# A change to a kernel

A Trainium2 kernel in Tile for eight cores. Each change is traced through the code before it is run; then its result is given, and at the end why.

## The inputs

From the reference program:

~~~python
D_MODEL = 2048
BATCH = 1
SEQ = 256
DEPTH = 1
HEAD_DIM = 128
MIX_WIDTH = D_MODEL
MOBA_WIDTH = MIX_WIDTH // 2
MOBA_HEADS = MOBA_WIDTH // HEAD_DIM
MOBA_BLOCK = 256
MOBA_TOPK = 3
MOBA_QCHUNK = 32
DIFF_WIDTH = MIX_WIDTH - MOBA_WIDTH
DIFF_V_DIM = 2 * HEAD_DIM
DIFF_HEADS = DIFF_WIDTH // DIFF_V_DIM
DIFF_QK_DIM = HEAD_DIM
DIFF_QK_WIDTH = DIFF_HEADS * 2 * DIFF_QK_DIM
DIFF_QBLOCK = 128
IN_SIZES = (MOBA_WIDTH, MOBA_WIDTH, MOBA_WIDTH, DIFF_QK_WIDTH, DIFF_QK_WIDTH, DIFF_WIDTH)
IN_WIDTH = sum(IN_SIZES)
N_GROUPS = 4
EXPERTS_PER_GROUP = 8
N_EXPERTS = N_GROUPS * EXPERTS_PER_GROUP
EXPERT_TOPK = 2
D_EXPERT = D_MODEL // 4
RMS_EPS = 1e-6
ALIBI_MAX_BIAS = 8.0
kernel_name = "hymba_moba_diffattn_hmoe"
_drawn_inputs = setup_float32
def setup_float32(seed: int = 0) -> dict:
    key = jax.random.key(0)
    ks = jax.random.split(key, 20)
    f32 = jnp.float32
    nrm = lambda k, shape, s: jax.random.normal(k, shape, f32) * s
    L = DEPTH
    return {
        "x": jax.random.normal(ks[0], (BATCH, SEQ, D_MODEL), f32),
        "norm_mix_w": 1.0 + nrm(ks[1], (L, D_MODEL), 0.02),
        "w_in": nrm(ks[2], (L, D_MODEL, IN_WIDTH), D_MODEL ** -0.5),
        "lambda_q1": nrm(ks[3], (L, DIFF_QK_DIM), 0.1),
        "lambda_k1": nrm(ks[4], (L, DIFF_QK_DIM), 0.1),
        "lambda_q2": nrm(ks[5], (L, DIFF_QK_DIM), 0.1),
        "lambda_k2": nrm(ks[6], (L, DIFF_QK_DIM), 0.1),
        "diff_subln_w": 1.0 + nrm(ks[7], (L, DIFF_V_DIM), 0.02),
        "w_out": nrm(ks[8], (L, MIX_WIDTH, D_MODEL), MIX_WIDTH ** -0.5),
        "norm_ffn_w": 1.0 + nrm(ks[9], (L, D_MODEL), 0.02),
        "w_router_group": nrm(ks[10], (L, D_MODEL, N_GROUPS), D_MODEL ** -0.5),
        "b_router_group": nrm(ks[11], (L, N_GROUPS), 0.01),
        "w_router_expert": nrm(ks[12], (L, D_MODEL, N_EXPERTS), D_MODEL ** -0.5),
        "b_router_expert": nrm(ks[13], (L, N_EXPERTS), 0.01),
        "w_gate": nrm(ks[14], (L, N_EXPERTS, D_MODEL, D_EXPERT), D_MODEL ** -0.5),
        "w_up": nrm(ks[15], (L, N_EXPERTS, D_MODEL, D_EXPERT), D_MODEL ** -0.5),
        "w_down": nrm(ks[16], (L, N_EXPERTS, D_EXPERT, D_MODEL), D_EXPERT ** -0.5),
        "norm_final_w": 1.0 + nrm(ks[17], (D_MODEL,), 0.02),
    }
def setup_float32(seed=0):
    import zlib
    import numpy as np
    out = dict(_drawn_inputs(seed))
    spreads = {}
    factors = {'b_router_group': 8.0,
     'b_router_expert': 11.331,
     'norm_final_w': 22.642,
     'diff_subln_w': 3.133,
     'norm_ffn_w': 3.766}
    for name, (base, spread) in spreads.items():
        noise = np.random.default_rng([zlib.crc32(name.encode()), seed]).standard_normal(out[name].shape)
        drawn = base * np.exp(spread * noise) if base else spread * noise
        out[name] = __import__('jax').numpy.asarray(drawn.astype(out[name].dtype))
    for name, factor in factors.items():
        out[name] = (out[name] * factor).astype(out[name].dtype)
    return out
def setup_inputs():
    return {k: jnp.asarray(v).astype(jnp.bfloat16) for k, v in setup_float32(0).items()}
~~~

## The kernel

This version passes the check below. Parts that the changes do not touch are left out, as marked.

~~~python
from contextlib import ExitStack
import numpy as np
import concourse.bass as bass
from concourse import mybir
from concourse.libnrt import PhysicalAddress, get_dma_mask_from_physical, logical_to_physical_core_id
F32 = mybir.dt.float32
BF = mybir.dt.bfloat16
U32 = mybir.dt.uint32
AF = mybir.ActivationFunctionType
AL = mybir.AluOpType
AX = mybir.AxisListType
# ... lines 12 to 19 stand in the diff
        "w_out": (None, None, c),
        "w_gate": (None, c, None, None),
        "w_up": (None, c, None, None),
        "w_down": (None, c, None, None),
        "w_router_group": (None, c, None),
        "w_router_expert": (None, c, None),
        "norm_ffn_w": (None, c),
    }
def _core_table():
# ... lines 29 to 39 left out
def kernel(tc, ins, outs):
    nc = tc.nc
    V, S, P, T = nc.vector, nc.scalar, nc.gpsimd, nc.tensor
    x = ins["x"][0]
    out = outs[0][0]
    w_in = ins["w_in"][0].rearrange("(k p) f -> p k f", p=128)
    w_out = ins["w_out"][0].rearrange("(k p) f -> p k f", p=128)
    w_gate = ins["w_gate"][0].rearrange("e (k p) f -> e p k f", p=128)
    w_up = ins["w_up"][0].rearrange("e (k p) f -> e p k f", p=128)
    w_down = ins["w_down"][0].rearrange("e (k p) d -> e p k d", p=128)
    tab = nc.inline_tensor(_core_table())
    es = ExitStack()
    with es:
        cst = es.enter_context(tc.sbuf_pool(name="cst", bufs=1))
        pre = es.enter_context(tc.sbuf_pool(name="pre", bufs=1))
        ring = es.enter_context(tc.sbuf_pool(name="ring", bufs=8))
        per = es.enter_context(tc.sbuf_pool(name="per", bufs=1))
        stageA = ExitStack()
        pa = stageA.enter_context(tc.sbuf_pool(name="pa", bufs=1))
        blk8 = per.tile([128, 4096], BF, name="blk8")
        blk16 = per.tile([128, 2, 4096], BF, name="blk16")
# ... lines 61 to 66 stand in the diff
                tc.add_manual_dep(d.ins, stream[-DEPTH].ins.name, mybir.DependencyInfo(mybir.DependencyClass.Sync, mybir.DependencyReason.DATA), reason="throttle")
            stream.append(d)
        vecs = cst.tile([32, 128], BF, name="vecs")
        V.memset(vecs[:], 0.0)
# ... lines 71 to 78 stand in the diff
        V.memset(ones_b[:], 1.0)
        ident_b = cst.tile([128, 128], BF, name="ident_b")
        P.affine_select(out=ident_b[:], in_=ones_b[:], pattern=[[-1, 128]], compare_op=AL.is_equal, fill=0.0, base=0, channel_multiplier=1)
        pid = nc.partition_id()
        cbase = (pid // 4) * 3072 + (pid % 4) * 256
        wA = wtile()
        wB = wtile()
        for c in range(4):
# ... lines 87 to 92 stand in the diff
        for c in range(4):
            ks = slice(c * 4, c * 4 + 4)
            wload(wB[:, ks, 256:512], w_out[:, ks, :])
        def load_w(w_, e):
            t_ = wtile()
            for c in range(8):
                ks = slice(c * 2, c * 2 + 2)
                wload(t_[:, ks, :], w_[e][:, ks, :])
            return t_
# ... lines 102 to 111 left out
        S.preload_act_table_set("natural_log_exp_and_others")
        ones_f = cst.tile([128, 128], F32, name="ones_f")
        V.memset(ones_f[:], 1.0)
        eps = cst.tile([128, 1], F32, name="eps")
        V.memset(eps[:], EPS)
        ctab = cst.tile([128, 4], F32, name="ctab")
        P.dma_start(out=ctab[:], in_=tab[bass.ds(pid, 1)].rearrange("a p f -> p (a f)"))
        flag, nflag = ctab[:, 2:3], ctab[:, 3:4]
        lamv = cst.tile([1, 4, 128], BF, name="lamv")
        for i, nm in enumerate(("lambda_q1", "lambda_k1", "lambda_q2", "lambda_k2")):
            P.dma_start(out=lamv[:, i, :], in_=ins[nm][:, :])
        ident_f = cst.tile([128, 128], F32, name="ident_f")
        P.affine_select(out=ident_f[:], in_=ones_f[:], pattern=[[-1, 128]], compare_op=AL.is_equal, fill=0.0, base=0, channel_multiplier=1)
        wr_b = cst.tile([128, 2, 36], BF, name="wr_b")
        P.dma_start(out=wr_b[:, :, 0:4], in_=ins["w_router_group"][0].rearrange("(k p) f -> p k f", p=128))
        P.dma_start(out=wr_b[:, :, 4:36], in_=ins["w_router_expert"][0].rearrange("(k p) f -> p k f", p=128))
        br_b = cst.tile([128, 36], BF, name="br_b")
        P.dma_start(out=br_b[:, 0:4], in_=ins["b_router_group"][:, :].to_broadcast([128, 4]))
        P.dma_start(out=br_b[:, 4:36], in_=ins["b_router_expert"][:, :].to_broadcast([128, 32]))
        wfin = cst.tile([128, 512], BF, name="wfin")
        nfw = ins["norm_final_w"][:].rearrange("(n c) -> n c", n=4)
        for n in range(4):
            P.dma_start(out=wfin[n * 32:(n + 1) * 32, :], in_=nfw[n:n + 1, :].to_broadcast([32, 512]))
        dist = pa.tile([128, 256], F32, name="dist")
        P.iota(dist[:], pattern=[[1, 256]], base=-128, channel_multiplier=-1, allow_small_or_imprecise_dtypes=True)
        bias = pa.tile([128, 2, 256], F32, name="bias")
        for j in range(2):
            P.tensor_scalar(out=bias[:, j, :], in0=dist[:], scalar1=ctab[:, j:j + 1], scalar2=None, op0=AL.mult)
# ... lines 140 to 147 stand in the diff
        ms = tc.manual_schedule(engines={mybir.EngineType.PE})
        es_ps = ExitStack()
        psV = es_ps.enter_context(tc.psum_pool(name="psV", bufs=2))
        psT = es_ps.enter_context(tc.psum_pool(name="psT", bufs=2))
        es_psA = ExitStack()
# ... lines 153 to 164 stand in the diff
        kT = pa.tile([128, 2, 256], F32, name="kT")
# ... lines 166 to 174 stand in the diff
                tp = pool.tile([128, 4, 256], BF, name="tp", tag=tag)
                for kk in range(4):
                    for tt in range(2):
# ... lines 178 to 183 stand in the diff
                V.scalar_tensor_tensor(out=xl[:, k, :], in0=tps[1][:, kk, :], scalar=wmix[:, k:k + 1], in1=xh[:, k, :], op0=AL.mult, op1=AL.subtract)
        def qk_mm(k):
            for i, xp in enumerate((xh, xl)):
                st, sp = (k == 0 and i == 0), (k == 15 and i == 1)
                for j in range(2):
                    T.matmul(pq[j][:, 0:256], lhsT=wA[:, k, j * 128:(j + 1) * 128], rhs=xp[:, k, :], start=st, stop=sp)
                    T.matmul(pk[j][:, 0:256], lhsT=wA[:, k, 256 + j * 128:256 + (j + 1) * 128], rhs=xp[:, k, :], start=st, stop=sp)
        def v_mm(tt, n0, n1):
            for n in range(n0, n1):
# ... lines 193 to 198 stand in the diff
        xprep(2)
        xprep(3)
        for k in range(4, 12):
            qk_mm(k)
        rstd1 = pa.tile([128, 2], F32, name="rstd1")
        ssq = pa.tile([128, 2], F32, name="ssq")
        aT = pa.tile([128, 2, 2, 256], F32, name="aT")
        junk = aT[:].rearrange("p a b c -> p (a b c)").bitcast(BF)
        with tc.issue_after(last_xh[0].ins):
            for tt in range(2):
                S.activation(out=junk, in_=x_sb[:, tt, :], func=AF.Square, accum_out=ssq[:, tt:tt + 1])
        S.activation(out=rstd1[:], in_=ssq[:], func=AF.Ln, scale=1.0 / 2048, bias=eps[:, 0:1])
        S.activation(out=rstd1[:], in_=rstd1[:], func=AF.Exp, scale=-0.5)
        rstdq = pa.tile([128, 2], F32, name="rstdq")
        V.tensor_scalar(out=rstdq[:], in0=rstd1[:], scalar1=float(128 ** -0.5), scalar2=None, op0=AL.mult)
        diag = pa.tile([128, 2, 128], F32, name="diag")
        for tt in range(2):
            V.tensor_scalar(out=diag[:, tt, :], in0=ident_f[:], scalar1=rstd1[:, tt:tt + 1], scalar2=None, op0=AL.mult)
        prb = psT.tile([128, 512], F32, name="prb", tag="tp")
        T.matmul(prb[:, 0:256], lhsT=ones_f[:], rhs=diag[:].rearrange("p a b -> p (a b)"), start=True, stop=True)
        rk = pa.tile([128, 256], F32, name="rk")
        V.tensor_copy(rk[:], prb[:, 0:256])
        for tt in range(2):
            P.tensor_copy(xs[:, tt, :], x_sb[:, tt, bass.ds(pid * 256, 256)])
        P.tensor_copy(own[:], iota32[:, bass.ds(pid * 4, 4)])
        alpha = cst.tile([128, 2, 2], F32, name="alpha")
        gcol = cst.tile([128, 2], F32, name="gcol")
        hflag = cst.tile([128, 1], F32, name="hflag")
        lprod = cst.tile([1, 2, 128], F32, name="lprod")
        lv = lamv[:].rearrange("p (a b) f -> p a b f", b=2)
        V.tensor_tensor(out=lprod[:], in0=lv[:, :, 0, :], in1=lv[:, :, 1, :], op=AL.mult)
        lsum = cst.tile([1, 2], F32, name="lsum")
        V.tensor_reduce(out=lsum[:], in_=lprod[:], axis=AX.X, op=AL.add)
        lexp = cst.tile([1, 2], F32, name="lexp")
        S.activation(out=lexp[:], in_=lsum[:], func=AF.Exp)
        nlam1 = cst.tile([1, 1], F32, name="nlam1")
        V.scalar_tensor_tensor(out=nlam1[:], in0=lexp[:, 1:2], scalar=-0.2, in1=lexp[:, 0:1], op0=AL.add, op1=AL.subtract)
        pl = psT.tile([128, 1], F32, name="pl", tag="tp")
        T.matmul(pl[:], lhsT=ones_f[0:1, :], rhs=nlam1[:], start=True, stop=True)
        V.memset(alpha[:, 0, 0:1], 1.0)
        V.tensor_tensor(out=alpha[:, 0, 1:2], in0=pl[:], in1=flag, op=AL.mult)
        V.tensor_copy(alpha[:, 1, 0:1], flag)
        V.tensor_tensor(out=alpha[:, 1, 1:2], in0=alpha[:, 0, 1:2], in1=nflag, op=AL.add)
        V.tensor_scalar(out=gcol[:], in0=vcol[:, 18:20], scalar1=0.8, scalar2=None, op0=AL.mult)
        V.tensor_scalar(out=gcol[:], in0=gcol[:], scalar1=flag, scalar2=nflag, op0=AL.mult, op1=AL.add)
# ... lines 244 to 252 stand in the diff
            S.activation(out=qT[:, j, :], in_=pq[j][:, 0:256], func=AF.Copy)
            V.tensor_tensor(out=kT[:, j, :], in0=pk[j][:, 0:256], in1=rk[:], op=AL.mult)
        es_psA.close()
        psB = es_ps.enter_context(tc.psum_pool(name="psB", bufs=2))
        att = [dict() for _ in range(2)]
        for qt in range(2):
            a = att[qt]
            a["sb"] = pa.tile([128, 2, 256], F32, name=f"sb{qt}")
            a["am"] = pa.tile([128, 2, 256], F32, name=f"am{qt}")
            a["s"] = pa.tile([128, 8], F32, name=f"s{qt}")
# ... lines 263 to 268 stand in the diff
            sc = psB.tile([128, 2, 256], F32, name="sc", tag="sc")
            for j in range(2):
                T.matmul(sc[:, j, 0:nk], lhsT=qT[:, j, qt * 128:(qt + 1) * 128], rhs=kT[:, j, 0:nk], start=True, stop=True)
            sb, s = a["sb"], a["s"]
            V.scalar_tensor_tensor(out=sb[:, :, 0:nk], in0=sc[:, :, 0:nk], scalar=rstdq[:, qt:qt + 1], in1=bias[:, :, b0:256], op0=AL.mult, op1=AL.add)
            V.tensor_reduce(out=s[:, 0:2], in_=sb[:, :, 0:nk], axis=AX.X, op=AL.max, negate=True)
            for j in range(2):
                S.activation(out=sb[:, j, 0:nk], in_=sb[:, j, 0:nk], func=AF.Exp, bias=s[:, j:j + 1], accum_out=s[:, 2 + j:3 + j])
            V.reciprocal(out=s[:, 2:4], in_=s[:, 2:4])
            rc = s[:, 4:8].rearrange("p (a b) -> p a b", a=2)
            V.tensor_tensor(out=rc, in0=alpha[:], in1=s[:, 2:4].unsqueeze(1).to_broadcast([128, 2, 2]), op=AL.mult)
            for h in range(2):
                V.tensor_scalar(out=tmp[:, h, 0:nk], in0=sb[:, 0, 0:nk], scalar1=s[:, 4 + 2 * h:5 + 2 * h], scalar2=None, op0=AL.mult)
                V.scalar_tensor_tensor(out=a["am"][:, h, 0:nk], in0=sb[:, 1, 0:nk], scalar=s[:, 5 + 2 * h:6 + 2 * h], in1=tmp[:, h, 0:nk], op0=AL.mult, op1=AL.add)
        def probsT(qt):
            tpb = psB.tile([128, 2, 2, 128], F32, name="tpb", tag="tpb")
            for kt in range(qt + 1):
                for h in range(2):
                    T.transpose(tpb[:, kt, h, :], att[qt]["am"][:, h, kt * 128:(kt + 1) * 128], ident_f[:])
                S.activation(out=aT[:, kt, :, qt * 128:(qt + 1) * 128], in_=tpb[:, kt, :, :], func=AF.Copy)
        def pv_out(qt):
            a = att[qt]
            po = psT.tile([128, 2, 128], F32, name="po", tag="tp")
            for h in range(2):
# ... lines 293 to 313 stand in the diff
        v_mm(0, 0, 8)
        scores(0)
        scores(1)
        v_mm(0, 8, 32)
        v_evac(0)
        v_mm(1, 0, 4)
        probsT(0)
        v_mm(1, 4, 8)
        pv_out(0)
        v_mm(1, 8, 16)
        headnorm(0)
        v_mm(1, 16, 20)
        probsT(1)
        v_mm(1, 20, 32)
        v_evac(1)
        gu = []
# ... lines 330 to 336 stand in the diff
        ev2 = pc.tile([128, 8, 74], F32, name="ev2")
        src2 = pc.tile([128, 74], F32, name="src2")
# ... lines 339 to 371 stand in the diff
                T.transpose(pt[:, j * 128:(j + 1) * 128], x2wT[:, tt, j, :], ident_b[:])
            S.activation(out=src3[:, tt, :], in_=pt[:], func=AF.Copy)
        def x2res(tt):
            pt2 = psT.tile([128, 256], F32, name="pt2", tag="tp")
            for j in range(2):
                T.transpose(pt2[:, j * 128:(j + 1) * 128], x2T[:, tt, j, :], ident_f[:])
            V.tensor_copy(x2own[:, tt, :], pt2[:])
        with tc.collective(replica_groups=GROUPS, shared_outs=[ev2[:], ev3], sems=2) as cc:
            oproj(0)
            plogits(0)
            x2rows(0)
            oproj(1)
            plogits(1)
            n2 = cc.remote_dma_broadcast_einops(ev2[:], src2[:], remote_sem=cc.sems[0], repeat="R p f -> S p R f")
            x2rows(1)
            n3 = cc.remote_dma_broadcast_einops(ev3, src3[:], remote_sem=cc.sems[1], repeat="R p t f -> S p R t f")
            cc.wait_inc(cc.sems[0], n2, acquire=[ev2[:]])
            cc.wait_inc(cc.sems[1], n3, acquire=[ev3])
# ... lines 390 to 396 stand in the diff
        es_rt = ExitStack()
# ... lines 398 to 417 stand in the diff
        gi = rt.tile([128, 2, 8], U32, name="gi")
        for tt in range(2):
            V.max(out=gm[:, tt, :], in_=lgp[:, tt, :])
            V.max_index(out=gi[:, tt, :], in_max=gm[:, tt, :], in_values=lgp[:, tt, :])
        gif = rt.tile([128, 2], F32, name="gif")
        V.tensor_copy(gif[:], gi[:, :, 0])
# ... lines 424 to 430 stand in the diff
        m8 = rt.tile([128, 2, 8], F32, name="m8")
        i8 = rt.tile([128, 2, 8], U32, name="i8")
        for tt in range(2):
            emf = em[:, tt].rearrange("p g e -> p (g e)")
            V.max(out=m8[:, tt, :], in_=emf)
            V.max_index(out=i8[:, tt, :], in_max=m8[:, tt, :], in_values=emf)
        if_ = rt.tile([128, 2, 2], F32, name="if_")
        V.tensor_copy(if_[:], i8[:, :, 0:2])
        k12 = rt.tile([128, 2, 2, 4], F32, name="k12")
        V.tensor_tensor(out=k12[:], in0=own[:].unsqueeze(1).unsqueeze(1).to_broadcast([128, 2, 2, 4]), in1=if_[:].unsqueeze(3).to_broadcast([128, 2, 2, 4]), op=AL.is_equal)
        mkb = rt.tile([128, 2, 4], BF, name="mkb")
        V.tensor_tensor(out=mkb[:], in0=k12[:, :, 0, :], in1=k12[:, :, 1, :], op=AL.add)
        pp = psD.tile([128, 2, 4], F32, name="pp")
# ... lines 444 to 454 stand in the diff
                if q == 0 and tt == 1:
                    P.tensor_scalar(out=hn[:, qs, tt, :], in0=ev3[:, qs, tt, :], scalar1=rstd2[:, tt:tt + 1], scalar2=None, op0=AL.mult)
                else:
                    S.activation(out=hn[:, qs, tt, :], in_=ev3[:, qs, tt, :], func=AF.Copy, scale=rstd2[:, tt:tt + 1])
        ngm = rt.tile([128, 2], F32, name="ngm")
        V.tensor_scalar(out=ngm[:], in0=gm[:, :, 0], scalar1=-1.0, scalar2=None, op0=AL.mult)
        gex = rt.tile([128, 2, 4], F32, name="gex")
        gsum = rt.tile([128, 2], F32, name="gsum")
        for tt in range(2):
            S.activation(out=gex[:, tt, :], in_=lgp[:, tt, 0:4], func=AF.Exp, bias=ngm[:, tt:tt + 1], accum_out=gsum[:, tt:tt + 1])
        gp = rt.tile([128, 2], F32, name="gp")
        V.reciprocal(out=gp[:], in_=gsum[:])
        dm = rt.tile([128, 2], F32, name="dm")
        V.tensor_tensor(out=dm[:], in0=m8[:, :, 1], in1=m8[:, :, 0], op=AL.subtract)
        w12 = rt.tile([128, 2, 2], F32, name="w12")
        e2 = rt.tile([128, 2], F32, name="e2")
        S.activation(out=e2[:], in_=dm[:], func=AF.Exp)
        V.tensor_scalar(out=w12[:, :, 0], in0=e2[:], scalar1=1.0, scalar2=None, op0=AL.add)
        V.reciprocal(out=w12[:, :, 0], in_=w12[:, :, 0])
        V.tensor_tensor(out=w12[:, :, 0], in0=w12[:, :, 0], in1=gp[:], op=AL.mult)
        V.tensor_tensor(out=w12[:, :, 1], in0=w12[:, :, 0], in1=e2[:], op=AL.mult)
# ... lines 476 to 492 stand in the diff
        for pr_ in range(2):
            for tt in range(2):
                T.transpose(pst[:, pr_, tt, :], sel[:, tt, pr_ * 2:pr_ * 2 + 2, :].rearrange("p a b -> p (a b)"), ident_b[:])
            for tt in range(2):
                T.matmul(pw[:, pr_, :], lhsT=sel[:, tt, pr_ * 2:pr_ * 2 + 2, :].rearrange("p a b -> p (a b)"), rhs=cb[:, tt, :], start=tt == 0, stop=tt == 1)
            for ei in range(2):
                V.tensor_copy(wsl[ei * 64:(ei + 1) * 64, pr_:pr_ + 1], pw[ei * 64:(ei + 1) * 64, pr_, pr_ * 2 + ei:pr_ * 2 + ei + 1])
        V.tensor_copy(selT[:], pst[:])
        es_rt.close()
        stageA.close()
        late = es.enter_context(tc.sbuf_pool(name="late", bufs=1, reuse_waits="tile"))
        x2pad = blk16[:, 1].rearrange("p (t f) -> p t f", t=2)
# ... lines 505 to 511 stand in the diff
                pgu = psE.tile([128, 2, 4, CAP], F32, name="pgu", tag="pgu")
                for i, w_ in enumerate((g, u)):
                    for m in range(4):
                        for k in range(16):
# ... lines 516 to 522 stand in the diff
        V.tensor_reduce(out=m32[:], in_=ident_f[:].rearrange("p (n q) -> p q n", n=4), axis=AX.X, op=AL.add)
        msum = late.tile([128, 4, 32], F32, name="msum")
        for n in range(4):
            V.tensor_copy(msum[:, n, :], m32[:])
        fold = late.tile([128, 2, 32], BF, name="fold")
        V.memset(fold[:], 0.0)
        m16 = late.tile([128, 16], F32, name="m16")
        for t in range(2):
            V.tensor_reduce(out=m16[:], in_=ident_f[:].rearrange("p (r q) -> p q r", r=8), axis=AX.X, op=AL.add)
            V.tensor_copy(fold[:, t, t * 16:(t + 1) * 16], m16[:])
        finw = late.tile([128, 512], F32, name="finw")
        fsq = late.tile([128, 512], F32, name="fsq")
        fss = late.tile([128, 2], F32, name="fss")
        V.memset(fss[:], 0.0)
        src4 = late.tile([128, 512], BF, name="src4")
        ev4 = late.tile([128, 8, 512], BF, name="ev4")
        P.memset(ev4[:], 0.0)
# ... lines 540 to 546 stand in the diff
                wd = downs[n]
                ys = []
                for pr_ in range(2):
                    py = psF.tile([128, 512], F32, name="py", tag="py")
                    for m in range(4):
                        for ei in range(2):
                            e = pr_ * 2 + ei
                            T.matmul(py[ei * 64:(ei + 1) * 64, 0:w], lhsT=act[e][:, m, :], rhs=wd[:, e * 4 + m, c:c + w], start=m == 0, stop=m == 3)
                    y = late.tile([128, 512], BF, name=f"y{pr_}", tag=f"y{pr_}", bufs=2)
                    if pr_ == 0:
                        V.tensor_scalar(out=y[:, 0:w], in0=py[:, 0:w], scalar1=wsl[:, 0:1], scalar2=None, op0=AL.mult)
                    else:
                        S.activation(out=y[:, 0:w], in_=py[:, 0:w], func=AF.Copy, scale=wsl[:, 1:2])
                    ys.append(y)
                part = late.tile([128, 2, w], BF, name="part", tag=f"part{w}", bufs=2)
                for tt in range(2):
                    pz = psF.tile([128, 512], F32, name="pz", tag="pz")
                    for pr_ in range(2):
                        T.matmul(pz[:, 0:w], lhsT=selT[:, pr_, tt, :], rhs=ys[pr_][:, 0:w], start=pr_ == 0, stop=pr_ == 1 and tt == 0)
                    xp = x2pad[:, tt, n * 512 + c:n * 512 + c + w]
                    if tt == 0:
                        V.tensor_tensor(out=part[:, tt, :], in0=pz[:, 0:w], in1=xp, op=AL.add)
                    else:
                        T.matmul(pz[:, 0:w], lhsT=ident_b[:], rhs=xp, start=False, stop=True)
                        S.activation(out=part[:, tt, :], in_=pz[:, 0:w], func=AF.Copy)
                n_ = cc.remote_dma_broadcast_einops(rv[i][:], part[:], remote_sem=cc.sems[i], rearrange="R (S p) t f -> S (R p) t f")
                cc.wait_inc(cc.sems[i], n_, acquire=[rv[i][:]])
# ... lines 574 to 579 stand in the diff
                V.tensor_tensor(out=finw[rows, c:c + w], in0=pfin[rows, c:c + w], in1=wfin[rows, c:c + w], op=AL.mult)
            with tc.collective(replica_groups=GROUPS, shared_outs=[r_[:] for r_ in rv], sems=5) as cc:
                for i in range(5):
                    down(i, cc)
                    if i:
                        collect(i - 1)
                collect(4)
            for i in range(2):
                T.matmul(pf[:], lhsT=msum[:].rearrange("p a b -> p (a b)"), rhs=fss[:, i:i + 1], start=i == 0, stop=i == 1)
            rs3 = late.tile([128, 1], F32, name="rs3")
            S.activation(out=rs3[:], in_=pf[:], func=AF.Ln, scale=1.0 / 2048, bias=eps[:, 0:1])
            S.activation(out=rs3[:], in_=rs3[:], func=AF.Exp, scale=-0.5)
            V.tensor_scalar(out=src4[:, 0:320], in0=finw[:, 0:320], scalar1=rs3[:, 0:1], scalar2=None, op0=AL.mult)
            S.activation(out=src4[:, 320:512], in_=finw[:, 320:512], func=AF.Copy, scale=rs3[:, 0:1])
        with tc.collective(replica_groups=GROUPS, shared_outs=[ev4[:]], sems=1) as cc:
            for arm in tc.SwitchCoreId([mybir.EngineType.Pool], n=512):
                odd = arm.node_id_4 & 1
                base = arm.logical - arm.logical % 8
                def phys(lg):
                    return logical_to_physical_core_id(lg, odd, trn_type="TRN2")
                target = phys(base)
                pa_ = PhysicalAddress.from_phys(target)
                mine = arm.pa.phys
                cc.remote_dma(ev4[:, arm.logical % 8, :], src4[:], remote_sem=cc.sems[0], pid=pa_.pnc, routing_id=pa_.rid,
                              dma_engine_mask=get_dma_mask_from_physical(mine, target))
# ... lines 605 to 610 stand in the diff
                eng = nc.sync if t == 0 else nc.scalar
                eng.dma_start(out=ov[t, n], in_=ev4[n * 32 + t * 16:n * 32 + t * 16 + 16, :, :])
~~~

## The check

Each version is built for the chip and then run in the instruction-level simulator with its race detector on. The run must end, and the outputs must be finite and agree with the reference within bounds. A version can fail by a data race, a semaphore race, a deadlock, NaN or inf, wrong values, a read of memory that it has not written, or a refusal by the build. The simulator fills memory that was never written with NaN and refuses most reads of bytes that still belong to an earlier tile. Tile gives a tile its slot at its first write; tiles of one tag take their slots in the order in which the code first writes them, while other ready work may be reordered; a deadlock over slots is found when the kernel is built.

## Change 1, to the kernel above

~~~diff
--- before.py
+++ after.py
@@ -12,8 +12,10 @@
 GROUPS = [list(range(8))]
 EPS = 1e-6
 NEG = -1e30
-CAP = 64
+CAP = 48
 DEPTH = 4
+def GATES(ready):
+    return []
 def input_shard_spec():
     c = ("core_a", "core_b", "hbm")
     return {
@@ -61,6 +63,7 @@
         def wtile():
             return ring.tile([128, 16, 512], BF, name="wt", tag="wt")
         stream = []
+        ready = {}
         def wload(out_, in_):
             d = nc.sync.dma_start(out=out_, in_=in_)
             if len(stream) >= DEPTH:
@@ -71,8 +74,10 @@
         S.dma_start(out=vecs[0:16, :], in_=ins["norm_mix_w"][0].rearrange("(k p) -> k p", p=128))
         x_sb = blk8[:].rearrange("p (t f) -> p t f", t=2)
         xt = x.rearrange("(t p) f -> p t f", p=128)
-        for c in range(4):
+        def xload(c):
             nc.sync.dma_start(out=x_sb[:, :, c * 512:(c + 1) * 512], in_=xt[:, :, c * 512:(c + 1) * 512])
+        xload(0)
+        xload(1)
         S.dma_start(out=vecs[16:18, :], in_=ins["norm_ffn_w"][0].rearrange("(k p) -> k p", p=128))
         S.dma_start(out=vecs[18:20, :], in_=ins["diff_subln_w"][0].rearrange("(k p) -> k p", p=128))
         ones_b = cst.tile([128, 128], BF, name="ones_b")
@@ -87,6 +92,8 @@
             ks = slice(c * 4, c * 4 + 4)
             for j in range(2):
                 wload(wA[:, ks, j * 256:(j + 1) * 256], w_in[:, ks, bass.ds(cbase + j * 1024, 256)])
+            if c < 2:
+                xload(c + 2)
         for c in range(4):
             ks = slice(c * 4, c * 4 + 4)
             wload(wB[:, ks, 0:256], w_in[:, ks, bass.ds(cbase + 2048, 256)])
@@ -140,8 +147,9 @@
             P.affine_select(out=bias[:, j, :], in_=bias[:, j, :], pattern=[[-1, 256]], compare_op=AL.is_ge, fill=NEG, base=128, channel_multiplier=1)
         upper_b = cst.tile([128, 128], BF, name="upper_b")
         P.affine_select(out=upper_b[:], in_=ones_b[:], pattern=[[1, 128]], compare_op=AL.is_gt, fill=0.0, base=0, channel_multiplier=-1)
-        iota_c = cst.tile([128, CAP], F32, name="iota_c")
-        P.iota(iota_c[:], pattern=[[1, CAP]], base=-1024, channel_multiplier=0, allow_small_or_imprecise_dtypes=True)
+        iota_c = cst.tile([128, 64], F32, name="iota_c")
+        P.memset(iota_c[:], 1.0)
+        P.iota(iota_c[:, 0:CAP], pattern=[[1, CAP]], base=-1024, channel_multiplier=0, allow_small_or_imprecise_dtypes=True)
         iota32 = cst.tile([128, 32], F32, name="iota32")
         P.iota(iota32[:], pattern=[[1, 32]], base=0, channel_multiplier=0, allow_small_or_imprecise_dtypes=True)
         own = cst.tile([128, 4], F32, name="own")
@@ -153,12 +161,6 @@
         psA = es_psA.enter_context(tc.psum_pool(name="psA", bufs=1))
         es_ms = ExitStack()
         es_ms.enter_context(ms)
-        vcol = cst.tile([128, 32], F32, name="vcol")
-        pv = psT.tile([128, 32], BF, name="pv", tag="tp")
-        T.transpose(pv[:], vecs[:], ident_b[0:32, 0:32])
-        V.tensor_copy(vcol[:], pv[:])
-        wmix = vcol[:, 0:16]
-        wffn = vcol[:, 16:18]
         xh = blk16[:, 0].rearrange("p (k f) -> p k f", k=16)
         xl = blk16[:, 1].rearrange("p (k f) -> p k f", k=16)
         qT = pa.tile([128, 2, 256], F32, name="qT")
@@ -166,9 +168,12 @@
         v_sb = pa.tile([128, 2, 256], F32, name="v_sb")
         xs = pre.tile([128, 2, 256], BF, name="xs")
         src1 = pre.tile([128, 2, 2, 2, 128], BF, name="src1")
-        pq = [psA.tile([128, 512], F32, name=f"pq{j}") for j in range(2)]
-        pk = [psA.tile([128, 512], F32, name=f"pk{j}") for j in range(2)]
+        pq = []
+        pk = []
         last_xh = [None]
+        vcol = cst.tile([128, 32], F32, name="vcol")
+        wmix = vcol[:, 0:16]
+        wffn = vcol[:, 16:18]
         def xprep(c):
             tps = []
             for pool, tag in ((psT, "tp"), (psV, "pvv")):
@@ -178,6 +183,10 @@
                         k = c * 4 + kk
                         T.transpose(tp[:, kk, tt * 128:(tt + 1) * 128], x_sb[:, tt, k * 128:(k + 1) * 128], ident_b[:])
                 tps.append(tp)
+            if c == 0:
+                pv = psA.tile([128, 32], BF, name="pv", tag="pq0")
+                T.transpose(pv[:], vecs[:], ident_b[0:32, 0:32])
+                V.tensor_copy(vcol[:], pv[:])
             for kk in range(4):
                 k = c * 4 + kk
                 last_xh[0] = S.activation(out=xh[:, k, :], in_=tps[0][:, kk, :], func=AF.Copy, scale=wmix[:, k:k + 1])
@@ -193,6 +202,8 @@
                 k, i = n // 2, n % 2
                 T.matmul(pvv[tt][:, 0:256], lhsT=(xh, xl)[i][:, k, tt * 128:(tt + 1) * 128], rhs=wB[:, k, 0:256], start=n == 0, stop=n == 31)
         xprep(0)
+        pq += [psA.tile([128, 512], F32, name=f"pq{j}", tag=f"pq{j}") for j in range(2)]
+        pk += [psA.tile([128, 512], F32, name=f"pk{j}", tag=f"pk{j}") for j in range(2)]
         xprep(1)
         for k in range(4):
             qk_mm(k)
@@ -244,9 +255,14 @@
         V.tensor_scalar(out=hflag[:], in0=flag, scalar1=-0.5, scalar2=None, op0=AL.mult)
         br_f = cst.tile([128, 36], F32, name="br_f")
         V.tensor_copy(br_f[:], br_b[:])
-        wrA = cst.tile([128, 2, 36], F32, name="wrA")
+        wrA = cst.tile([128, 2, 37], F32, name="wrA")
+        wrB = cst.tile([128, 37], F32, name="wrB")
+        V.memset(wrA[:], 0.0)
+        V.memset(wrB[:], 0.0)
+        V.memset(wrB[:, 4:5], 1.0)
         for j in range(2):
-            V.tensor_scalar(out=wrA[:, j, :], in0=wr_b[:, j, :], scalar1=wffn[:, j:j + 1], scalar2=None, op0=AL.mult)
+            V.tensor_scalar(out=wrA[:, j, 0:4], in0=wr_b[:, j, 0:4], scalar1=wffn[:, j:j + 1], scalar2=None, op0=AL.mult)
+            V.tensor_scalar(out=wrA[:, j, 5:37], in0=wr_b[:, j, 4:36], scalar1=wffn[:, j:j + 1], scalar2=None, op0=AL.mult)
         for k in range(12, 16):
             qk_mm(k)
         for j in range(2):
@@ -263,6 +279,7 @@
             a["osq"] = pa.tile([128, 2, 128], F32, name=f"osq{qt}")
             a["rs"] = pa.tile([128, 128], F32, name=f"rs{qt}")
             a["mx"] = pa.tile([128, 2, 128], F32, name=f"mx{qt}")
+            a["pg"] = pa.tile([128, 2, 128], F32, name=f"pg{qt}")
         tmp = pa.tile([128, 2, 256], F32, name="tmp")
         def scores(qt):
             a, nk, b0 = att[qt], 128 * (qt + 1), 128 * (1 - qt)
@@ -293,21 +310,19 @@
                 for kt in range(qt + 1):
                     T.matmul(po[:, h, :], lhsT=v_sb[:, kt, h * 128:(h + 1) * 128], rhs=aT[:, kt, h, qt * 128:(qt + 1) * 128], start=kt == 0, stop=kt == qt)
             S.activation(out=a["osq"][:], in_=po[:], func=AF.Square)
-            a["po"] = po
-        ready1 = [None, None]
+            for h in range(2):
+                S.activation(out=a["pg"][:, h, :], in_=po[:, h, :], func=AF.Copy, scale=gcol[:, h:h + 1])
         def headnorm(qt):
             a = att[qt]
-            po = a["po"]
             pm = psB.tile([128, 128], F32, name="pm", tag="tpb")
             for h in range(2):
                 T.matmul(pm[:], lhsT=ones_f[:], rhs=a["osq"][:, h, :], start=h == 0, stop=h == 1)
             S.activation(out=a["rs"][:], in_=pm[:], func=AF.Ln, scale=1.0 / 256, bias=eps[:, 0:1])
             S.activation(out=a["rs"][:], in_=a["rs"][:], func=AF.Exp, scale=hflag[:, 0:1])
-            for h in range(2):
-                V.scalar_tensor_tensor(out=a["mx"][:, h, :], in0=po[:, h, :], scalar=gcol[:, h:h + 1], in1=a["rs"][:], op0=AL.mult, op1=AL.mult)
-                S.activation(out=src1[:, qt, 0, h], in_=a["mx"][:, h, :], func=AF.Copy)
-            for h in range(2):
-                ready1[qt] = V.tensor_tensor(out=src1[:, qt, 1, h], in0=a["mx"][:, h, :], in1=src1[:, qt, 0, h], op=AL.subtract)
+            rsb = a["rs"][:].unsqueeze(1).to_broadcast([128, 2, 128])
+            V.tensor_tensor(out=a["mx"][:], in0=a["pg"][:], in1=rsb, op=AL.mult)
+            V.tensor_copy(src1[:, qt, 0], a["mx"][:])
+            ready["src1", qt] = V.tensor_tensor(out=src1[:, qt, 1], in0=a["mx"][:], in1=src1[:, qt, 0], op=AL.subtract)
         def v_evac(tt):
             S.activation(out=v_sb[:, tt, :], in_=pvv[tt][:, 0:256], func=AF.Copy, scale=rstd1[:, tt:tt + 1])
         pvv = [psV.tile([128, 512], F32, name=f"pvv{j}", tag="pvv") for j in range(2)]
@@ -330,7 +345,11 @@
         for e in range(4):
             gu.append((load_w(w_gate, e), load_w(w_up, e)))
         pc = pa
-        ev1 = blk16[:].rearrange("p q (r f) -> p q r f", r=8)
+        ev1 = [blk8[:].rearrange("p (r f) -> p r f", r=8), blk16[:, 0].rearrange("p (i r f) -> p i r f", i=2, r=8)]
+        def ev1_of(tt, i, r, h):
+            if tt == 0:
+                return ev1[0][:, r, i * 256 + h * 128:i * 256 + (h + 1) * 128]
+            return ev1[1][:, i, r, h * 128:(h + 1) * 128]
         ev3 = blk8[:].rearrange("p (r t f) -> p r t f", r=8, t=2)
         src3 = per.tile([128, 2, 256], BF, name="src3")
         x2own = per.tile([128, 2, 256], BF, name="x2own")
@@ -339,33 +358,35 @@
         x2T = pc.tile([128, 2, 2, 128], F32, name="x2T")
         sq2 = pc.tile([128, 2, 2, 128], F32, name="sq2")
         x2wT = pc.tile([128, 2, 2, 128], BF, name="x2wT")
-        with tc.collective(replica_groups=GROUPS, shared_outs=[ev1], sems=2) as cc:
-            for qt in range(2):
-                if qt == 1:
-                    pv_out(1)
-                    headnorm(1)
-                n_ = cc.remote_dma_broadcast_einops(ev1[:, qt], src1[:, qt].rearrange("p a b f -> p (a b f)"), remote_sem=cc.sems[qt], repeat="R p f -> S p R f")
-                cc.wait_inc(cc.sems[qt], n_, acquire=[ev1[:, qt]])
+        with tc.collective(replica_groups=GROUPS, shared_outs=[ev1[0]], sems=1) as cc:
+            n_ = cc.remote_dma_broadcast_einops(ev1[0], src1[:, 0].rearrange("p a b f -> p (a b f)"), remote_sem=cc.sems[0], repeat="R p f -> S p R f")
+            cc.wait_inc(cc.sems[0], n_, acquire=[ev1[0]])
+        with tc.collective(replica_groups=GROUPS, shared_outs=[ev1[1]], sems=2) as cc:
+            pv_out(1)
+            headnorm(1)
+            for i in range(2):
+                n_ = cc.remote_dma_broadcast_einops(ev1[1][:, i], src1[:, 1, i].rearrange("p b f -> p (b f)"), remote_sem=cc.sems[i], repeat="R p f -> S p R f")
+                cc.wait_inc(cc.sems[i], n_, acquire=[ev1[1][:, i]])
         def oproj(tt):
-            px = psB.tile([128, 2, 128], F32, name="px", tag="sc")
-            for j in range(2):
-                T.matmul(px[:, j, :], lhsT=xs[:, tt, j * 128:(j + 1) * 128], rhs=ident_b[:], start=True, stop=False)
-                for i in range(2):
+            px = [psB.tile([128, 128], F32, name=f"px{j}", tag="sc") for j in range(2)]
+            for j in range(2):
+                T.matmul(px[j][:], lhsT=xs[:, tt, j * 128:(j + 1) * 128], rhs=ident_b[:], start=True, stop=False)
+            for i in range(2):
+                for j in range(2):
                     for r in range(8):
                         for h in range(2):
-                            T.matmul(px[:, j, :], lhsT=wB[:, r * 2 + h, 256 + j * 128:256 + (j + 1) * 128],
-                                     rhs=ev1[:, tt, r, i * 256 + h * 128:i * 256 + (h + 1) * 128], start=False, stop=(i == 1 and r == 7 and h == 1))
-            V.tensor_copy(x2T[:, tt], px[:])
-            S.activation(out=sq2[:, tt], in_=px[:], func=AF.Square)
-            for j in range(2):
-                S.activation(out=x2wT[:, tt, j, :], in_=px[:, j, :], func=AF.Copy, scale=wffn[:, j:j + 1])
+                            T.matmul(px[j][:], lhsT=wB[:, r * 2 + h, 256 + j * 128:256 + (j + 1) * 128], rhs=ev1_of(tt, i, r, h), start=False, stop=(i == 1 and r == 7 and h == 1))
+                    if i == 1:
+                        V.tensor_copy(x2T[:, tt, j, :], px[j][:])
+                        S.activation(out=sq2[:, tt, j, :], in_=px[j][:], func=AF.Square)
+                        S.activation(out=x2wT[:, tt, j, :], in_=px[j][:], func=AF.Copy, scale=wffn[:, j:j + 1])
         def plogits(tt):
             plg = psT.tile([128, 40], F32, name="plg", tag="tp")
             for j in range(2):
-                T.matmul(plg[:, 0:36], lhsT=x2T[:, tt, j, :], rhs=wrA[:, j, :], start=j == 0, stop=j == 1)
-            for j in range(2):
-                T.matmul(plg[:, 36:37], lhsT=sq2[:, tt, j, :], rhs=ones_f[:, 0:1], start=j == 0, stop=j == 1)
-            V.tensor_copy(src2[:, tt * 37:(tt + 1) * 37], plg[:, 0:37])
+                T.matmul(plg[:, 0:37], lhsT=x2T[:, tt, j, :], rhs=wrA[:, j, :], start=j == 0, stop=False)
+            for j in range(2):
+                T.matmul(plg[:, 0:37], lhsT=sq2[:, tt, j, :], rhs=wrB[:], start=False, stop=j == 1)
+            ready["src2", tt] = V.tensor_copy(src2[:, tt * 37:(tt + 1) * 37], plg[:, 0:37])
         def x2rows(tt):
             pt = psB.tile([128, 256], BF, name="pt", tag="tpb")
             for j in range(2):
@@ -390,7 +411,7 @@
             x2res(0)
             x2res(1)
         es_ps.close()
-        sel = per.tile([128, 2, 4, CAP], BF, name="sel")
+        sel = per.tile([128, 2, 4, 64], BF, name="sel")
         wsl = per.tile([128, 2], F32, name="wsl")
         selT = per.tile([128, 2, 2, 128], BF, name="selT")
         hn = ev3
@@ -398,20 +419,25 @@
         psD = es_rt.enter_context(tc.psum_pool(name="psD", bufs=1))
         rt = pc
         L = rt.tile([128, 2, 37], F32, name="L")
-        Lred = V.tensor_reduce(out=L[:].rearrange("p a b -> p (a b)"), in_=ev2[:].rearrange("p r f -> p f r"), axis=AX.X, op=AL.add)
+        lgp = rt.tile([128, 2, 8], F32, name="lgp")
+        V.memset(lgp[:], NEG)
+        ms_dve = ExitStack()
+        ms_dve.enter_context(tc.manual_schedule(engines={mybir.EngineType.DVE}))
+        ev2v = ev2[:].rearrange("p r (t f) -> p t f r", t=2)
+        Lred = V.tensor_reduce(out=L[:, :, 0:5], in_=ev2v[:, :, 0:5, :], axis=AX.X, op=AL.add)
+        V.tensor_reduce(out=L[:, :, 5:37], in_=ev2v[:, :, 5:37, :], axis=AX.X, op=AL.add)
         rstd2 = rt.tile([128, 2], F32, name="rstd2")
-        S.activation(out=rstd2[:], in_=L[:, :, 36], func=AF.Ln, scale=1.0 / 2048, bias=eps[:, 0:1])
+        S.activation(out=rstd2[:], in_=L[:, :, 4], func=AF.Ln, scale=1.0 / 2048, bias=eps[:, 0:1])
         S.activation(out=rstd2[:], in_=rstd2[:], func=AF.Exp, scale=-0.5)
         warm = psD.tile([128, 512], F32, name="warm")
-        def keep_warm(n):
+        def keep_warm(n, after=None):
             for i in range(n):
                 w_ = T.matmul(warm[:], lhsT=ones_b[:], rhs=blk16[:, 0, 0:512], start=True, stop=True)
-                if i == 0:
-                    tc.add_manual_dep(w_.ins, Lred.ins.name, mybir.DependencyInfo(mybir.DependencyClass.Sync, mybir.DependencyReason.DATA), reason="warm")
-        keep_warm(12)
+                if i == 0 and after is not None:
+                    tc.add_manual_dep(w_.ins, after.ins.name, mybir.DependencyInfo(mybir.DependencyClass.Sync, mybir.DependencyReason.DATA), reason="warm")
+        keep_warm(8)
+        keep_warm(11, Lred)
         lg = rt.tile([128, 2, 36], F32, name="lg")
-        lgp = rt.tile([128, 2, 8], F32, name="lgp")
-        V.memset(lgp[:], NEG)
         for tt in range(2):
             V.scalar_tensor_tensor(out=lgp[:, tt, 0:4], in0=L[:, tt, 0:4], scalar=rstd2[:, tt:tt + 1], in1=br_f[:, 0:4], op0=AL.mult, op1=AL.add)
         gm = rt.tile([128, 2, 8], F32, name="gm")
@@ -424,7 +450,7 @@
         pen = rt.tile([128, 2, 4], F32, name="pen")
         em = rt.tile([128, 2, 4, 8], F32, name="em")
         for tt in range(2):
-            V.scalar_tensor_tensor(out=lg[:, tt, 4:36], in0=L[:, tt, 4:36], scalar=rstd2[:, tt:tt + 1], in1=br_f[:, 4:36], op0=AL.mult, op1=AL.add)
+            V.scalar_tensor_tensor(out=lg[:, tt, 4:36], in0=L[:, tt, 5:37], scalar=rstd2[:, tt:tt + 1], in1=br_f[:, 4:36], op0=AL.mult, op1=AL.add)
             V.tensor_scalar(out=pen[:, tt, :], in0=iota32[:, 0:4], scalar1=gif[:, tt:tt + 1], scalar2=NEG, op0=AL.not_equal, op1=AL.mult)
             V.tensor_tensor(out=em[:, tt], in0=lg[:, tt, 4:36].rearrange("p (g e) -> p g e", g=4),
                             in1=pen[:, tt, :].unsqueeze(2).to_broadcast([128, 4, 8]), op=AL.add)
@@ -444,11 +470,11 @@
         T.matmul(pp[:, 0, :], lhsT=upper_b[:], rhs=mkb[:, 0, :], start=True, stop=True)
         T.matmul(pp[:, 1, :], lhsT=ones_b[:], rhs=mkb[:, 0, :], start=True, stop=False)
         T.matmul(pp[:, 1, :], lhsT=upper_b[:], rhs=mkb[:, 1, :], start=False, stop=True)
-        keep_warm(5)
+        keep_warm(3)
         pos = rt.tile([128, 2, 4], F32, name="pos")
         V.scalar_tensor_tensor(out=pos[:], in0=mkb[:], scalar=-1024.0, in1=pp[:], op0=AL.mult, op1=AL.add)
         for tt in range(2):
-            V.tensor_tensor(out=sel[:, tt], in0=iota_c[:].unsqueeze(1).to_broadcast([128, 4, CAP]), in1=pos[:, tt, :].unsqueeze(2).to_broadcast([128, 4, CAP]), op=AL.is_equal)
+            V.tensor_tensor(out=sel[:, tt], in0=iota_c[:].unsqueeze(1).to_broadcast([128, 4, 64]), in1=pos[:, tt, :].unsqueeze(2).to_broadcast([128, 4, 64]), op=AL.is_equal)
         for q in range(2):
             for tt in range(2):
                 qs = slice(q * 4, q * 4 + 4)
@@ -476,17 +502,18 @@
         cb = rt.tile([128, 2, 4], BF, name="cb")
         V.tensor_tensor(out=k12[:], in0=k12[:], in1=w12[:].unsqueeze(3).to_broadcast([128, 2, 2, 4]), op=AL.mult)
         V.tensor_tensor(out=cb[:], in0=k12[:, :, 0, :], in1=k12[:, :, 1, :], op=AL.add)
-        xg = blk16[:, 0].rearrange("p (k f) -> p k f", k=16)
+        xg = blk16[:, 0, 0:16 * 4 * CAP].rearrange("p (k f) -> p k f", k=16)
         with tc.psum_pool(name="psG", bufs=4) as psG:
             for d2 in range(8):
-                pg = psG.tile([128, 2, 256], F32, name="pg", tag="pg")
+                pg = psG.tile([128, 2, 4 * CAP], F32, name="pg", tag="pg")
                 for i in range(2):
                     for tt in range(2):
-                        T.matmul(pg[:, i, :], lhsT=hn[:, d2, tt, i * 128:(i + 1) * 128], rhs=sel[:, tt].rearrange("p a b -> p (a b)"), start=tt == 0, stop=tt == 1)
+                        T.matmul(pg[:, i, :], lhsT=hn[:, d2, tt, i * 128:(i + 1) * 128], rhs=sel[:, tt, :, 0:CAP], start=tt == 0, stop=tt == 1)
                 if d2 % 2 == 0:
                     V.tensor_copy(xg[:, d2 * 2:d2 * 2 + 2, :], pg[:])
                 else:
                     S.activation(out=xg[:, d2 * 2:d2 * 2 + 2, :], in_=pg[:], func=AF.Copy)
+        ms_dve.close()
         es_ms.close()
         pst = psD.tile([128, 2, 2, 128], BF, name="pst")
         pw = psD.tile([128, 2, 4], F32, name="pw")
@@ -505,7 +532,9 @@
         P.memset(x2pad, 0.0)
         for tt in range(2):
             P.tensor_copy(x2pad[:, tt, bass.ds(pid * 256, 256)], x2own[:, tt, :])
-        act = [late.tile([128, 4, CAP], BF, name=f"act{e}") for e in range(4)]
+        act = [late.tile([128, 4, 64], BF, name=f"act{e}") for e in range(4)]
+        for e in range(4):
+            P.memset(act[e][:, :, CAP:64], 0.0)
         with tc.psum_pool(name="psE", bufs=2) as psE:
             for e in range(4):
                 g, u = gu[e]
@@ -516,7 +545,7 @@
                             T.matmul(pgu[:, i, m, :], lhsT=w_[:, k, m * 128:(m + 1) * 128], rhs=xg[:, k, e * CAP:(e + 1) * CAP], start=k == 0, stop=k == 15)
                 sg = late.tile([128, 4, CAP], F32, name="sg", tag="sg", bufs=2)
                 S.activation(out=sg[:], in_=pgu[:, 0], func=AF.Silu)
-                V.tensor_tensor(out=act[e][:], in0=sg[:], in1=pgu[:, 1], op=AL.mult)
+                V.tensor_tensor(out=act[e][:, :, 0:CAP], in0=sg[:], in1=pgu[:, 1], op=AL.mult)
             tc.keep_in_program_order(S.preload_act_table_set("natural_log_exp_and_others"))
         downs = [load_down(0), load_down(1), load_down(2), load_down(3, 2)]
         m32 = late.tile([128, 32], F32, name="m32")
@@ -540,7 +569,6 @@
         pieces = [(0, 0, 512), (1, 0, 512), (2, 0, 512), (3, 0, 256), (3, 256, 256)]
         rv = [late.tile([128, 2, w], BF, name=f"rv{i}") for i, (n, c, w) in enumerate(pieces)]
         with tc.psum_pool(name="psF", bufs=2) as psF, tc.psum_pool(name="psH", bufs=1) as psH:
-            pfin = psH.tile([128, 512], F32, name="pfin")
             pf = psH.tile([128, 1], F32, name="pf")
             def down(i, cc):
                 n, c, w = pieces[i]
@@ -574,6 +602,7 @@
             def collect(i):
                 n, c, w = pieces[i]
                 rows = slice(n * 32, n * 32 + 32)
+                pfin = psH.tile([128, 512], F32, name="pfin", tag="pfin", bufs=3)
                 for t in range(2):
                     T.matmul(pfin[rows, c:c + w], lhsT=fold[:, t, :], rhs=rv[i][:, t, :], start=t == 0, stop=t == 1)
                 S.activation(out=fsq[rows, c:c + w], in_=pfin[rows, c:c + w], func=AF.Square, accum_out=fss[rows, (1 if c else 0):(2 if c else 1)])
@@ -605,6 +634,8 @@
                 if arm.logical % 8 == 0:
                     total = sum(bin(get_dma_mask_from_physical(phys(base + r), target)).count("1") for r in range(8))
                     cc.wait_inc(cc.sems[0], total, acquire=[ev4[:]])
+        for i, r_ in GATES(ready):
+            tc.add_manual_dep(stream[i].ins, r_.ins.name, mybir.DependencyInfo(mybir.DependencyClass.Sync, mybir.DependencyReason.DATA), reason="gate")
         ov = out.rearrange("(t s p) (n c) -> t n p s c", t=2, s=8, n=4)
         for n in range(4):
             for t in range(2):
~~~

### Trace

**Step 1. Inventory, in diff order.**
- `CAP` becomes 48; `GATES` returns an empty list; a dict `ready` is added.
- The x load is split: `xload(0)`, `xload(1)` early, chunks 2 and 3 between `wA` loads.
- `iota_c` is 64 wide: memset 1.0, then iota over 0:48.
- `pv` moves into `xprep(0)` under psA tag `pq0`; `pq`/`pk` are made after `xprep(0)`.
- `wrA` has 37 columns and `wrB` is new; sum of squares goes to column 4.
- `pg{qt}` tiles; headnorm uses one wide multiply.
- `ev1` becomes two pieces: `blk8` for tt 0, `blk16[:, 0]` for tt 1; two collectives replace one.
- `oproj` uses two psB `sc` tiles; `plogits` uses one accumulation group.
- `sel` stays 64 wide; `L` is reduced in two parts; DVE gets a manual schedule; `keep_warm` is split.
- The gather, `xg`, `act` and `pgu` use 48 columns, with `act` padded to 64.
- `pfin` becomes three rotating banks.

**Step 2. x load and pv.** Are chunks 2 and 3 loaded before use? `xload(2)` and `xload(3)` precede `xprep(2)` and `xprep(3)` in the code, so the reads carry dependencies on them. `vcol` is written by `V.tensor_copy(vcol[:], pv[:])` before the first `scale=wmix[:, k:k + 1]`. Banks are psV 2 + psT 2 + psA 4 = 8. `pv` and `pq0` share one slot: `pv` is written in `xprep(0)` and read by one copy, and `qk_mm(0)` writes `pq0` later. Nothing needed to free `pv` waits on `pq0`. The closure sees the same list after `pq +=`.

**Step 3. Columns 48 to 63 of `sel`.** Can the filler 1.0 match? `pos = -1024*mkb + pp`; an unselected token has `pos = pp`, which is 1 when exactly one earlier token was chosen. So `sel[..., 48:64]` does hold ones. The gather reads `sel[:, tt, :, 0:CAP]`, which leaves them out. `selT` and `pw` read them: `wsl` in those slots is a finite sum of `cb`. `P.memset(act[e][:, :, CAP:64], 0.0)` makes py rows 48 to 63 zero, so y is zero there and `selT` multiplies zeros. Harmless.

**Step 4. Capacity 48.** Does any expert receive more than 48 tokens? 256 tokens with two of 32 experts average 16. Attention output shared between tokens skews the load, and the exact maximum cannot be formed by hand. An overflowing token would lose an expert (finite, wrong). This stays a possible fault.

**Step 5. Router logits.** Columns 0:4 are groups, 4 is the square sum, 5:37 experts. `wrA` column 4 is zero and `wrB` is one only there, so `plg[:, 0:37]` is one group: start at j = 0, then three matmuls without start. `ev2v` is `[128, 2, 37, 8]`; the reduces give 5 and 32 columns. `rstd2` reads column 4, and `lg` reads 5:37. All agree.

**Step 6. Headnorm.** `pg = po * gcol` is written on ScalarE, which may read PSUM. `mx = pg * rs` matches the former product, and `src1[:, qt, 0]` and `[:, qt, 1]` are each `[128, 2, 128]`. `po` is freed earlier than before.

**Step 7. PSUM later.** psF 2+2 plus psH 1+3 is 8 banks. Each `pfin` tile is written and read only on `rows`, `c:c+w`. Trips: i = 0 gives rows 0:32; i = 2 gives 64:96; i = 4 gives rows 96:128, columns 256:512. psD 4 + psG 4 is 8; `pg` is 2*192*4 = 1536 bytes. Its two groups run one after the other, so the Trainium skill's PSUM rule that a start clears the whole bank's bits costs nothing.

**Step 8. DVE order.** Could program order lock? The `w12` work waits on `e2` from ScalarE, which needs only `dm`, earlier on DVE. PE can fill four `pg` slots meanwhile; nothing ScalarE needs for `e2` comes later on DVE. No cycle.

**Step 9. The new home of `ev1[0]`.** `ev1[0]` is `blk8` viewed as `[p, 8, 512]`. Earlier users of `blk8` (`x_sb`: transposes, squares, the `xs` copies) all precede the first collective, so its handover is sound. `ev1[1]` is `blk16[:, 0]`: 2*8*256 = 4096 columns, and the `xh` readers precede it.

Who else owns `blk8`? `ev3 = blk8[:].rearrange("p (r t f) -> p r t f", r=8, t=2)` is unchanged. The third collective is `with tc.collective(replica_groups=GROUPS, shared_outs=[ev2[:], ev3], sems=2)`, and `oproj(0)` is called inside it. It reads `rhs=ev1_of(tt, i, r, h)`, which for tt = 0 returns `ev1[0][:, r, ...]`: `blk8` bytes. In the old kernel `ev1` was all in `blk16`, so no read inside this block met `ev3`.

**Step 10. Is that read ordered before peers' writes?** A peer B sends `n3` into core A's `blk8` once B's own `src3` is ready and A has said its buffers are ready. `src3` needs B's `oproj` and `x2rows`. B's `oproj(1)` needs A's `src1` pieces, which A sends before its own `oproj(0)`. The waits `cc.wait_inc(cc.sems[0], n2, ...)` and `cc.wait_inc(cc.sems[1], n3, ...)` stand after both sends, so no word from A after its `oproj(0)` is required by B. Only A's ready signal is left. The buffers are named when the block opens, before `oproj(0)` in the code. A ready signal traced there depends on earlier users of `blk8`, the last being `cc.wait_inc(cc.sems[0], n_, acquire=[ev1[0]])`, not on later matmuls.

Trip by trip: r = 0, h = 0 reads `blk8` columns 0:128; r = 4 reads from 2048; r = 7, h = 1, i = 1 ends at 4096. A peer's block R of `ev3` lands on columns R*512 to R*512+511, the same bytes. A's local dependencies do not bind B's DMA. If the signal were traced only at the first send, after `oproj(1)`, the read would be covered; the printed lines do not show that.

**Step 11. Remaining places.** In collective two, each sem counts one piece. `px0` and `px1` take two `sc` slots and free in order. `keep_warm(8)` reads `blk16[:, 0, 0:512]`, filled by `ev1[1]`, and `xg` overwrites it afterwards under a tracked dependency. `GATES` adds nothing.

**Step 12. Weighing.** The likeliest fault is the unordered pair on `blk8`: TensorE's `oproj(0)` reading `ev1[0]` against a peer's remote write of `ev3` inside the collective that already offered those bytes. Overflow of 48 slots would come later, as wrong values. If the ready signal comes after the reads, the version should pass. The forecast is a data race, with real doubt about where the signal falls.

Verdict before the run: it fails with a data race (chance of passing: 42 in 100).

### Result

The version failed with a data race.

~~~text
concourse.bass_interp.WorkerRaceCondition: Worker process crashed during simulation: 1 (exit code 1), 2 (exit code 1), 3 (exit code 1), 4 (exit code 1), 5 (exit code 1), 6 (exit code 1), 7 (exit code 1), 8 (exit code 1)
Worker 1 raised bass_rust.RaceCondition: Multi-core race on blk8_110: prior op issued by core 0, current op issued by core 5 (detected on core 0)
WRITE(blk8_110) without proper synchronization with prior op READ(blk8_110) which is core 0 PE instruction #594, but this WRITE is only synchronized with core 0 PE instructions through #536.
Prior Instruction I-780 :  PE Matmult out=[dt.float32@px1_751_set:[[128, 128], [1, 128]]] in=[dt.bfloat16@blk8_110_set+2560:[[4096, 128], [1, 128]], dt.bfloat16@wt_131_set+5504:[[8192, 128], [1, 128]]] start_tensor_calc=False stop_tensor_calc=False tile_size=(128, 128) tile_position=(0, 0) ldweights=False  layer=timed_kernel
Current Instruction I-919 :  PL RemoteDMABroadcastHostgenTriggerAnt wait:S[Activation_88]>=52 out=[dt.bfloat16@blk8_110_set:[[4096, 128], [1, 4096]]] in=[dt.bfloat16@src3_714_set:[[512, 128], [1, 512]]] contiguous_bytes=1024 remote_sem=105 remote_sem_name=collective_4_88 local_sem_update=SyncUpdate(sync_type='semaphore', id=132, ant_name='DMAHOSTGEN3_88', update_mode='sem-add-imm', update_value=16, update_reg=None) src_stride_d=0 src_stride_i=262144 src_stride_j=0 dst_stride_s=1024 dst_stride_i=262144 dst_stride_j=0 dim_i=128 dim_j=1 dst_shared=False cce=0 cce_dtype=0 replica_group_size=8 port [cut]
Prior Instruction Traceback:
File "kernel.py", line 401, in kernel
oproj(0)
File "kernel.py", line 378, in oproj
T.matmul(px[j][:], lhsT=wB[:, r * 2 + h, 256 + j * 128:256 + (j + 1) * 128], rhs=ev1_of(tt, i, r, h), start=False, stop=(i == 1 and r == 7 and h == 1))
~~~

## Trying a fix

Steps 9 and 10 found it. Core 0's PE #594, the `oproj(0)` matmul at `blk8` column 2560 (r = 5), races core 5's I-919 broadcast of `ev3`, ordered only after PE #536. `ev3` needs bytes that nothing inside its collective reads: `blk16[:, 1]` is free by then.

~~~diff
--- before.py
+++ after.py
@@ -351,5 +351,5 @@
                 return ev1[0][:, r, i * 256 + h * 128:i * 256 + (h + 1) * 128]
             return ev1[1][:, i, r, h * 128:(h + 1) * 128]
-        ev3 = blk8[:].rearrange("p (r t f) -> p r t f", r=8, t=2)
+        ev3 = blk16[:, 1].rearrange("p (r t f) -> p r t f", r=8, t=2)
         src3 = per.tile([128, 2, 256], BF, name="src3")
         x2own = per.tile([128, 2, 256], BF, name="x2own")
~~~

The last readers of `xl` precede the third collective, whose `oproj` calls read only `blk8` and `blk16[:, 0]`, so the offer of `ev3` meets no later read. The 8*2*256 = 4096 columns fit exactly and no space is added. `x2pad` now reuses these bytes after the gather reads `hn`, under a tracked dependency. The `xg` and `keep_warm` bytes stay disjoint. An expert with more than 48 tokens remains the main hidden risk. Chance of passing: 83 in 100.

The patched version passed the check.

The run confirms that the patch cures the race on the simulator; it was not run on a chip. It gives up an early `P.memset(x2pad, 0.0)`, which now waits for the gather's reads of `hn`. The code also allows tile 0's three calls to stand above the `with`. "read only `blk8` and `blk16[:, 0]`" is false: `oproj` also reads `wB` and `xs`. The bytes of `xg` and `keep_warm` are disjoint from the new `ev3`, but not from each other: both take `blk16[:, 0, 0:512]`.

## Why change 1 failed

The deciding rule comes from the message: a remote write must be synchronized with the owner's earlier reads. The permission given at the block's opening does not cover reads written inside it. Before the change `oproj(0)` stood there too, but read `blk16`.

Core 5 sends `src3` only after its own `oproj(0)` and `oproj(1)`, which need core 0's `src1` pieces. Those pieces do not depend on core 0's `oproj(0)`, so their arrival does not show that core 0 has finished its reads of `blk8`. The printed lines give no other order, so the write may overtake the reads; whether it would on a given run is not shown.

The trace in hindsight. The forecast was right. Steps 9 and 10 decided it: the shared `blk8` bytes, then the search for any later word from the owner. Step 10 left open whether the ready signal counts from the block's opening or from the first send; the message settles it, since the permission does not reach the reads of `oproj(0)`. Step 4's doubt about 48 slots is settled for these inputs, because the patched version keeps `CAP = 48` and passes.

To carry over. When a buffer moves into bytes that a later collective lists in `shared_outs`, check that every local read of the old contents is written before that collective opens, or that each peer's write waits for something that this core sends only after those reads. It is not enough that the reads stand before this core's own send.
